# A change to a kernel

A Trainium2 kernel in raw Bass for eight cores. Each change is traced through the code before it is run; then its result is given, and at the end why.

## The inputs

From the reference program:

~~~python
D_MODEL = 1024
BATCH = 8
SEQ = 2048
DEPTH = 1
DEC_BATCH = 128
DEC_SEQ = 1
N_META = 16
CHUNK = 64
HA = 4
DKA = 128
DVA = 128
CONV_A = 4
C_A = 2 * HA * DKA + HA * DVA
HB = 4
DKB = 128
DVB = 256
GATE_RANK = 16
GLA_GATE_NORM = 16.0
D_FF = 2816
CONV_F = 3
EPS = 1e-6
PROJ_SIZES = [HA * DKA, HA * DKA, HA * DVA, HA * DVA, HA, HA,
              HB * DKB, HB * DKB, HB * DVB, HB * DVB, GATE_RANK, D_MODEL, D_MODEL]
D_IN = int(sum(PROJ_SIZES))
def setup_inputs(seed: int = 0) -> dict:
    key = jax.random.key(seed)
    ks = jax.random.split(key, 32)
    nrm = lambda k, s, sc: jax.random.normal(k, s, jnp.float32) * sc
    gain = lambda k, s: 1.0 + 0.01 * jax.random.normal(k, s, jnp.float32)
    dt = jnp.exp(jax.random.uniform(ks[10], (DEPTH, HA), jnp.float32) * (jnp.log(0.1) - jnp.log(1e-3)) + jnp.log(1e-3))
    return {
        'x_prompt': nrm(ks[0], (BATCH, SEQ, D_MODEL), 1.0),
        'x_sample': nrm(ks[1], (DEC_BATCH, DEC_SEQ, D_MODEL), 1.0),
        'state_delta': nrm(ks[2], (DEPTH, DEC_BATCH, HA, DKA, DVA), 0.1),
        'state_delta_conv': nrm(ks[3], (DEPTH, DEC_BATCH, CONV_A - 1, C_A), 1.0),
        'state_gla': nrm(ks[4], (DEPTH, DEC_BATCH, HB, DKB, DVB), 0.1),
        'state_ffn_conv': nrm(ks[5], (DEPTH, DEC_BATCH, CONV_F - 1, D_FF), 1.0),
        'meta_tokens': nrm(ks[6], (N_META, D_MODEL), 1.0),
        'norm_mix': gain(ks[7], (DEPTH, D_MODEL)),
        'w_in': nrm(ks[8], (DEPTH, D_MODEL, D_IN), D_MODEL ** -0.5),
        'w_conv_a': nrm(ks[9], (DEPTH, CONV_A, C_A), CONV_A ** -0.5),
        'a_log': jnp.log(jax.random.uniform(ks[11], (DEPTH, HA), jnp.float32, 1.0, 16.0)),
        'dt_bias': dt + jnp.log(-jnp.expm1(-dt)),
        'w_gk2': nrm(ks[12], (DEPTH, GATE_RANK, HB * DKB), GATE_RANK ** -0.5),
        'b_gk': nrm(ks[13], (DEPTH, HB * DKB), 0.1),
        'onorm_a': gain(ks[14], (DEPTH, DVA)),
        'onorm_b': gain(ks[15], (DEPTH, DVB)),
        'w_a_out': nrm(ks[16], (DEPTH, HA * DVA, D_MODEL), (HA * DVA) ** -0.5),
        'w_b_out': nrm(ks[17], (DEPTH, HB * DVB, D_MODEL), (HB * DVB) ** -0.5),
        'w_o': nrm(ks[18], (DEPTH, D_MODEL, D_MODEL), D_MODEL ** -0.5),
        'norm_ffn': gain(ks[19], (DEPTH, D_MODEL)),
        'w_ffn_in': nrm(ks[20], (DEPTH, D_MODEL, 2 * D_FF), D_MODEL ** -0.5),
        'w_conv_f': nrm(ks[21], (DEPTH, CONV_F, D_FF), CONV_F ** -0.5),
        'b_conv_f': nrm(ks[22], (DEPTH, D_FF), 0.01),
        'w_ffn_out': nrm(ks[23], (DEPTH, D_FF, D_MODEL), D_FF ** -0.5),
        'norm_final': gain(ks[24], (D_MODEL,)),
    }
~~~

## The kernel

This version passes the check below. Parts that the changes do not touch are left out, as marked.

~~~python
import numpy as np
import concourse.bass as bass
import concourse.mybir as mybir
from concourse.bass_utils import run_bass_kernel_spmd
from contextlib import ExitStack
F32 = mybir.dt.float32
BF16 = mybir.dt.bfloat16
AF = mybir.ActivationFunctionType
ALU = mybir.AluOpType
D = 1024
NPC = 2064
NT = 2080
DEC0 = 2064
TILES = [(0, 16)] + [(16 + 128 * i, 128) for i in range(16)] + [(2064, 16)]
# ... lines 15 to 25 left out
        self.top = SB_BASE
# ... lines 27 to 54 left out
IN_SHAPES = {
# ... lines 56 to 61 left out
    "c_ident": [128, 128], "c_tribd": [128, 128], "c_blk": [128, 128], "c_mbig": [128, 128], "c_mneg": [128, 128],
    "c_tris": [128, 128], "c_trisuf": [128, 128], "c_m01": [128, 128], "c_sel": [16, 2048],
}
OUT_SHAPES = {
    "y_p": [2048, D], "y_s": [16, D], "nd_p": [4, 128, 128], "ndc_p": [3, 1536], "ng_p": [4, 128, 256],
    "nfc_p": [2, DFF], "nd_s": [16, 4, 128, 128], "ndc_s": [16, 3, 1536], "ng_s": [16, 4, 128, 256], "nfc_s": [16, 2, DFF],
}
def build():
    nc = bass.Bass("TRN2", target_bir_lowering=False)
    I = {k: nc.dram_tensor(k, v, F32, kind="ExternalInput").ap() for k, v in IN_SHAPES.items()}
    O = {k: nc.dram_tensor(k, v, F32, kind="ExternalOutput").ap() for k, v in OUT_SHAPES.items()}
    pe, act, dve, pool, sp = nc.tensor, nc.scalar, nc.vector, nc.gpsimd, nc.sync
    st = ExitStack()
    with st:
        sb = SbAlloc(nc)
        PB = [st.enter_context(nc.psum_tensor("pb%d" % b, [128, 512], F32)) for b in range(8)]
        stage_sems, n_sem = [], [0]
        def sem(name):
            n_sem[0] += 1
            stage_sems.append(nc.alloc_semaphore(name="%s_%d" % (name, n_sem[0])))
            return stage_sems[-1]
        def stage_end():
            nc.all_engine_barrier()
            nc.clear_and_free_semaphores(stage_sems)
            stage_sems.clear()
            nc.all_engine_barrier()
        def pbf(b):
            return PB[b][:, :].bitcast(BF16)
# ... lines 90 to 93 left out
        def tr(out, in_, ident):
            return pe.transpose(out, in_, ident)
        def af(out, in_, func, **kw):
            return act.activation(out=out, in_=in_, func=func, **kw)
# ... lines 98 to 103 left out
        def stt(out, in0, scalar, in1, op0, op1):
            return dve.scalar_tensor_tensor(out=out, in0=in0, scalar=scalar, in1=in1, op0=op0, op1=op1)
        def bc(col, n):
            return col.unsqueeze(2).broadcast_to([col.shape[0], col.shape[1], n])
        def tiles_upto(c):
            return sum(1 for (a, m) in TILES if a < c)
        def w_in_blk(c0, ncol):
            return I["w_in"][:, c0:c0 + ncol].rearrange("(k p) n -> p k n", p=128)
        cn = {}
        ld_c = sem("ld_c")
        cnames = ["c_ident", "c_tribd", "c_blk", "c_mbig", "c_mneg", "c_tris", "c_trisuf", "c_m01"]
        for k in cnames:
            cn[k] = sb(k, [128, 128], F32)
        ident_f = cn["c_ident"]
        ident_b = sb("ident_b", [128, 128], BF16)
        ones_f = sb("ones_f", [128, 128], F32)
        eps_col = sb("eps_col", [128, 4], F32)
        vec = sb("vecs", [128, 16], F32)
        onA_bc = sb("onA_bc", [128, 128], F32)
        onB_bc = sb("onB_bc", [128, 256], F32)
        oncol = sb("oncol", [128, 4], F32)
        wcaT = sb("wcaT", [128, 12, 4], F32)
        m_x1 = sb.top
        hT = sb("hT", [128, 8, NT], BF16)
        oaT = sb("oaT", [128, 4, NT], BF16)
        m_ob = sb.top
        obT = sb("obT", [128, 8, NT], BF16)
        decqb = sb("decqb", [128, 8, 16], F32)
        m_lr = sb.top
        lrbT = sb("lrbT", [17, NT], F32)
        wgk = sb("wgk", [17, 512], F32)
# ... lines 135 to 179 stand in the diff
            ld_nw, a_sq, a_ln, a_rs, a_ev = sem("ld_nw"), sem("a_sq"), sem("a_ln"), sem("a_rs"), sem("a_ev")
            d_hb, d_ev, p_tr = sem("d_hb"), sem("d_ev"), sem("p_tr")
            hb = [sb("hb%d" % i, [128, D], BF16) for i in range(2)]
            jk = sb("jk", [128, 2, D], BF16)
            nst = sb("nst", [128, 18, 4], F32)
            def sp_norm():
                sp.dma_start(out=wt[:, :], in_=wt_src).then_inc(ld_nw, 16)
                if x_src is None:
                    return
                for ti in range(18):
                    n = TILES[ti][1]
                    if ti >= 2:
                        sp.wait_ge(d_hb, ti - 1)
                    sp.dma_start(out=x_of(ti), in_=x_src(ti)).then_inc(x_in[ti % 2], 16)
            def act_norm():
                for ti in range(18):
                    c0, n = TILES[ti]
                    if x_src is not None:
                        act.wait_ge(x_in[ti % 2], 16 * (ti // 2 + 1))
                    if ti >= 2:
                        act.wait_ge(a_sq, ti - 1)
                    af(jk[0:n, ti % 2, :], x_of(ti), AF.Square, accum_out=nst[0:n, ti, 0:1])
                    af(nst[0:n, ti, 3:4], eps_col[0:n, 0:1], AF.Copy).then_inc(a_sq, 1)
                    act.wait_ge(a_sq, ti + 1)
                    af(nst[0:n, ti, 1:2], nst[0:n, ti, 0:1], AF.Ln, scale=1.0 / D, bias=eps_col[0:n, 0:1]).then_inc(a_ln, 1)
                    act.wait_ge(a_ln, ti + 1)
                    af(nst[0:n, ti, 2:3], nst[0:n, ti, 1:2], AF.Exp, scale=-0.5).then_inc(a_rs, 1)
# ... lines 207 to 209 left out
            def act_ev(ti):
                c0, n = TILES[ti]
                act.wait_ge(p_tr, ti + 1)
                af(dst[:, :, c0:c0 + n], pbf(1).rearrange("p (k c) -> p k c", k=8)[:, :, 0:n], AF.Copy).then_inc(a_ev, 1)
            def dve_norm():
                dve.wait_ge(ld_nw, 16)
                for ti in range(18):
                    c0, n = TILES[ti]
                    dve.wait_ge(a_rs, ti + 1)
                    if ti >= 2:
                        dve.wait_ge(p_tr, ti - 1)
                    stt(hb[ti % 2][0:n, :], x_of(ti), nst[0:n, ti, 2:3], wt[0:n, :], ALU.mult, ALU.mult).then_inc(d_hb, 1)
                    if ti % 2 == 1:
                        dve_ev(ti - 1)
            def dve_ev(ti):
                c0, n = TILES[ti]
                dve.wait_ge(p_tr, ti + 1)
                dve.tensor_copy(out=dst[:, :, c0:c0 + n], in_=pbf(0).rearrange("p (k c) -> p k c", k=8)[:, :, 0:n]).then_inc(d_ev, 1)
            def pe_norm():
                for ti in range(18):
                    n = TILES[ti][1]
                    bk = ti % 2
                    pe.wait_ge(d_hb, ti + 1)
                    if ti >= 2:
                        if bk:
                            pe.wait_ge(a_ev, ti // 2)
                        else:
                            pe.wait_ge(d_ev, ti // 2)
                    for kc in range(8):
                        i = tr(pbf(bk)[:, kc * 128:kc * 128 + n], hb[bk][0:n, kc * 128:(kc + 1) * 128], ident_b[0:n, 0:n])
                    i.then_inc(p_tr, 1)
            sp_norm()
            act_norm()
            dve_norm()
            pe_norm()
        def tile_src(ti):
            if ti == 0:
                return I["meta"][0:16, :]
# ... lines 248 to 259 stand in the diff
        def plan_jobs(parts):
            plan = []
            for n in parts:
                s = wnext[0] % 3
                wnext[0] += 1
                wcount[s] += 16 * n
                plan.append((s, wcount[s]))
            return plan
        def alloc_wsl():
            return [sb("wsl%d" % i, [128, 8, 512], BF16) for i in range(3)]
        kvT = sb("kvT", [128, 8, NT], BF16)
        def qkv(cc, cols):
            return oaT[:, cc, cols] if cc < 4 else kvT[:, cc - 4, cols]
        decq = sb("decq", [128, 12, 16], F32)
        bg_all = sb("bg_all", [128, 18, 8], F32)
        m_delta = sb.top
        lastpre = sb("lastpre", [128, 12, 3], F32)
# ... lines 277 to 282 stand in the diff
        sb.top = m_work
        cv = sb("cv", [128, NT], F32)
        m_work, sb.top = sb.top, m_ob
        sv = [sb("sv%d" % i, [128, NT], F32) for i in range(2)]
        sq = [sb("sq%d" % i, [128, NT], F32) for i in range(2)]
        sb.top = m_work
        rn = [sb("rn%d" % i, [128, 512], F32) for i in range(2)]
# ... lines 290 to 295 stand in the diff
        p_pre, a_pre, g_pre, g_set = sem("p_pre"), sem("a_pre"), sem("g_pre"), sem("g_set")
        d_cvs, d_cv, a_sv, a_sq2 = sem("d_cvs"), sem("d_cv"), sem("a_sv"), sem("a_sq2")
        p_ss, a_lns, a_rn, d_qk = sem("p_ss"), sem("a_lns"), sem("a_rn"), sem("d_qk")
        p_bg, d_bg, p_cvo, d_cvo = sem("p_bg"), sem("d_bg"), sem("p_cvo"), sem("d_cvo")
        def store(eng, out, in_):
            n_out[0] += 16
            return eng.dma_start(out=out, in_=in_).then_inc(st_out, 16)
        def sp_qkv():
            sp.dma_start(out=sdc_sb[:, :, :], in_=I["sdc"][:, :, :]).then_inc(ld_sdc, 16)
            sp.wait_ge(ld_sdc, 16)
            store(sp, O["ndc_s"][:, 0:2, :], sdc_sb[:, 1:3, :])
            sp.wait_ge(d_cvo, 3)
            store(sp, O["ndc_s"][:, 2, :], cvo)
            sp.wait_ge(d_cvo, 6)
            store(sp, O["ndc_p"][:, :], cvo2)
        def pool_qkv():
# ... lines 312 to 319 stand in the diff
                pool.tensor_copy(out=lastpre[:, cc, :], in_=p[:, NPC:3 + NPC])
                pool.tensor_copy(out=decpre[:, cc, :], in_=p[:, 3 + DEC0:3 + NT]).then_inc(g_pre, 1)
                if cc == 5:
                    pool.wait_ge(p_pre, 20)
                    pool.dma_start(out=wsl[wplan[3][0]][:, :, 0:8], in_=w_in_blk(BA, 8)).then_inc(wld[wplan[3][0]], 16)
        def pe_qkv():
            pe.wait_ge(ld_sdc, 16)
            for cc in range(12):
# ... lines 328 to 330 left out
                for r in range(3):
                    i = tr(PB[bk][:, r * 16:r * 16 + 16], sdc_sb[0:16, r, cc * 128:(cc + 1) * 128], ident_f[0:16, 0:16])
                i.then_inc(p_prev, 1)
            def proj(cc):
                slot, target = wplan[cc // 4]
                pe.wait_ge(wld[slot], target)
                for s, (c0, n) in enumerate(SLABS):
# ... lines 338 to 340 left out
                    for kc in range(8):
                        i = mm(PB[idx % 4][:, 0:n], wsl[slot][:, kc, (cc % 4) * 128:(cc % 4 + 1) * 128], hT[:, kc, c0:c0 + n], kc == 0, kc == 7)
# ... lines 343 to 357 left out
            slot, target = wplan[3]
            pe.wait_ge(wld[slot], target)
            for ti in range(18):
                c0, n = TILES[ti]
                for kc in range(8):
                    i = mm(PB[6][0:n, ti * 8:ti * 8 + 8], hT[:, kc, c0:c0 + n], wsl[slot][:, kc, 0:8], kc == 0, kc == 7)
            i.then_inc(p_bg, 1)
            pe.wait_ge(g_pre, 12)
            for cc in range(12):
                if cc % 4 == 0 and cc:
                    pe.wait_ge(d_cvo, cc // 4)
                i = tr(PB[7][0:16, (cc % 4) * 128:(cc % 4) * 128 + 128], decpre[:, cc, :], ident_f[:, :])
                if cc % 4 == 3:
                    i.then_inc(p_cvo, 1)
            for cc in range(12):
                if cc % 4 == 0:
                    pe.wait_ge(d_cvo, 3 + cc // 4)
                i = tr(PB[7][0:3, (cc % 4) * 128:(cc % 4) * 128 + 128], lastpre[:, cc, :], ident_f[:, :])
                if cc % 4 == 3:
                    i.then_inc(p_cvo, 1)
        def act_qkv():
            for cc in range(12):
                act.wait_ge(p_prev, cc + 1)
                af(prevT[:, cc, :, :].rearrange("p a b -> p (a b)"), PB[4 + cc % 2][:, 0:48], AF.Copy).then_inc(a_prev, 1)
            def ev_pre(cc):
                for s, (c0, n) in enumerate(SLABS):
# ... lines 384 to 390 left out
                    af(pre[cc % 2][:, 3 + c0:3 + c0 + n], PB[idx % 4][:, 0:n], AF.Copy).then_inc(a_pre, 1)
            def silu(cc):
# ... lines 393 to 402 left out
                af(sq[cc % 2][:, :], sv[cc % 2][:, :], AF.Square).then_inc(a_sq2, 1)
# ... lines 404 to 406 left out
            for cc in range(12):
                if cc + 2 < 12:
                    ev_pre(cc + 2)
                if cc < 8:
                    for s, (c0, n) in enumerate(SLABS):
# ... lines 412 to 415 left out
                        af(rn[r % 2][:, 0:n], PB[4 + r % 2][:, 0:n], AF.Ln, bias=eps_col[:, 0:1]).then_inc(a_lns, 1)
                        act.wait_ge(a_lns, r + 1)
                        if cc < 4:
                            af(rn[r % 2][:, 0:n], rn[r % 2][:, 0:n], AF.Exp, scale=-0.5, bias=eps_col[:, 1:2]).then_inc(a_rn, 1)
                        else:
                            af(rn[r % 2][:, 0:n], rn[r % 2][:, 0:n], AF.Exp, scale=-0.5).then_inc(a_rn, 1)
                if cc + 1 < 12:
                    silu(cc + 1)
        def dve_qkv():
            def conv(cc):
# ... lines 426 to 432 left out
                ts(cv[:, DEC0:NT], p[:, 3 + DEC0:3 + NT], wcaT[:, cc, 3:4], ALU.mult).then_inc(d_cvs, 1)
# ... lines 434 to 439 left out
            for cc in range(12):
                if cc + 1 < 12:
                    conv(cc + 1)
                if cc < 8:
                    for s, (c0, n) in enumerate(SLABS):
                        r = 5 * cc + s
                        dve.wait_ge(a_rn, r + 1)
                        tt(qkv(cc, slice(c0, c0 + n)), sv[cc % 2][:, c0:c0 + n], rn[r % 2][:, 0:n], ALU.mult).then_inc(d_qk, 1)
# ... lines 448 to 466 left out
        nc.all_engine_barrier()
        sb.top = m_delta
# ... lines 469 to 521 left out
        def act_scalars():
# ... lines 523 to 525 left out
            af(V(32, 36), V(32, 36), AF.Exp).then_inc(s_act, 1)
            act.wait_ge(s_act, 2)
            af(V(32, 36), V(32, 36), AF.Ln, bias=eps_col[:, 2:3]).then_inc(s_act, 1)
            act.wait_ge(s_dve, 3)
            af(V(20, 24), V(12, 16), AF.Exp).then_inc(s_act, 1)
            af(V(24, 28), V(32, 36), AF.Exp).then_inc(s_act, 1)
            act.wait_ge(s_dve, 5)
            af(scd[0:16, 20:24], scd[0:16, 8:12], AF.Exp).then_inc(s_act, 1)
# ... lines 534 to 566 left out
        def pe_scalars():
# ... lines 568 to 570 left out
            mm(PB[1][0:16, 256:260], cn["c_blk"][0:16, 0:16], gall[0:16, 0:4]).then_inc(s_pe, 1)
            pe.wait_ge(s_dve, 7)
            mm(PB[0][:, 0:192], ones_f[0:16, :], dX[0:16, :]).then_inc(s_pe, 1)
        def pool_delta():
            pool.memset(S[:, :, :].rearrange("p h c -> p (h c)"), 0.0)
            pool.memset(Sbf[:, :, :].rearrange("p h c -> p (h c)"), 0.0).then_inc(g_zero, 1)
            pool.dma_start(out=wfl[:, :, :], in_=w_in_blk(QB, 512)).then_inc(ld_fl, 16)
            pool.dma_start(out=wlr[:, :, :], in_=w_in_blk(LRB, 16)).then_inc(ld_lr, 16)
            pool.dma_start(out=wv0[:, :, :], in_=w_in_blk(VB, 512)).then_inc(ld_v0, 16)
            pool.memset(lrbT[:, :], 1.0).then_inc(g_lr, 1)
            hb = dbc[:, 0:64].rearrange("p (h b) -> p h b", h=4)
# ... lines 582 to 603 left out
            def P0_of(t):
# ... lines 605 to 608 left out
                pool.tensor_tensor(out=P[0][0:n, :, 0:n], in0=B[0][0:n, :, 0:n],
                                   in1=ident_b[0:n, 0:n].unsqueeze(1).broadcast_to([n, 4, n]), op=ALU.add).then_inc(g_P0, 1)
            def dec_state(b):
# ... lines 612 to 615 left out
                pool.tensor_tensor(out=Sn[s][:, :, :], in0=Sd[s][:, :, :], in1=bc(hb[:, :, b], 128), op=ALU.mult).then_inc(g_Sg, 1)
# ... lines 617 to 627 left out
            for step in range(-2, 17):
# ... lines 629 to 643 left out
                if step == 5:
                    pool.wait_ge(p_fl, 20)
                    pool.dma_start(out=wfl[:, :, :], in_=w_in_blk(KB, 512)).then_inc(ld_fl, 16)
        def sp_delta():
            sp.dma_start(out=wgk[0:16, :], in_=I["w_gk2"][:, :]).then_inc(ld_gk, 16)
            sp.dma_start(out=wgk[16:17, :], in_=I["b_gk"][0:1, :]).then_inc(ld_gk, 16)
            for b in range(16):
# ... lines 651 to 654 left out
                sp.dma_start(out=Sd[s][:, :, :], in_=I["sd"][b].rearrange("h k v -> k h v")).then_inc(ld_S[s], 16)
# ... lines 656 to 816 left out
        def pe_delta():
            pe_scalars()
            pe.wait_ge(s_dve, 9)
            for step in range(-2, 17):
                R, Q, F, b = step, step + 1, step + 2, step - 1
                rec, inv, first, dec = R >= 0, 0 <= Q < 17, F < 17, b >= 0
# ... lines 823 to 939 left out
        def act_fill(step, place):
# ... lines 941 to 946 left out
            if cc == 8:
                act.wait_ge(g_lr, 1)
                af(lrbT[0:16, c0:c0 + n], PB[7][0:16, 0:n], AF.Copy).then_inc(a_fl, 1)
# ... lines 950 to 952 left out
            af(obT[:, cc, c0:c0 + n], PB[7][:, 0:n], AF.Copy).then_inc(a_fl, 1)
        def act_delta():
            act_scalars()
            for step in range(-2, 17):
                R, Q, F, b = step, step + 1, step + 2, step - 1
                rec, inv, first, dec = R >= 0, 0 <= Q < 17, F < 17, b >= 0
# ... lines 959 to 991 left out
            af(fin[:, 64:128], PB[0][:, 64:128], AF.Ln, scale=1.0 / 128, bias=eps_col[:, 0:1]).then_inc(a_df, 1)
            act.wait_ge(a_df, 1)
            af(fin[:, 64:128], fin[:, 64:128], AF.Exp, scale=-0.5).then_inc(a_df, 1)
# ... lines 995 to 1047 left out
        def dve_S(t, ci):
# ... lines 1049 to 1053 left out
            for h in range(4):
                stt(S[:, h, :], S[:, h, :], col[t % 3][:, ci, h:h + 1], heads(5)[:, h, :], ALU.mult, ALU.add).then_inc(d_S, 1)
# ... lines 1056 to 1063 left out
        def dve_dec_err(b):
            dve.wait_ge(a_ks, b + 1)
            hb = dbc[:, 64:128].rearrange("p (h b) -> p h b", h=4)
            tt(derr[:, b, :], ksq[:, b, :, 1], hb[:, :, b], ALU.mult).then_inc(d_e1, 1)
# ... lines 1068 to 1074 left out
        def dve_delta():
# ... lines 1076 to 1078 left out
            for step in range(-2, 17):
                R, Q, F, b = step, step + 1, step + 2, step - 1
                rec, inv, first, dec = R >= 0, 0 <= Q < 17, F < 17, b >= 0
# ... lines 1082 to 1132 left out
            ts(oaT[:, :, DEC0:NT], hb4(odec[:, :]), oncol[:, 0:1], ALU.mult).then_inc(d_df, 1)
# ... lines 1134 to 1145 left out
        wld, wcount, st_out, n_out = [sem("wld%d" % i) for i in range(3)], [0, 0, 0], sem("st_out"), [0]
        sb.top = m_top
# ... lines 1148 to 1182 left out
        for step in range(-1, 17):
# ... lines 1184 to 1190 left out
        for step in range(-2, 17):
# ... lines 1192 to 1215 left out
        def sp_gla():
            for b in range(16):
# ... lines 1218 to 1221 left out
                sp.dma_start(out=Sg[s][:, :, :], in_=I["sg"][b].rearrange("h k v -> k h v")).then_inc(ld_G[s], 16)
# ... lines 1223 to 1229 left out
        def pool_gla():
            pool.dma_start(out=wv[1][:, :, :], in_=w_in_blk(VB + 512, 512)).then_inc(ld_v1, 16)
            pool.dma_start(out=wza[:, :, :], in_=w_in_blk(ZA, 512)).then_inc(ld_za, 16)
            pool.dma_start(out=wrb[:, :, :], in_=w_in_blk(RB, 1024)).then_inc(ld_rb, 16)
# ... lines 1234 to 1307 left out
        def pe_decv(b, half):
# ... lines 1309 to 1317 left out
            mm(PB[1][:, :], ident_b[0:16, b:b + 1].broadcast_to([16, 128]), vdec[0:16, half * 512:(half + 1) * 512]).then_inc(b_vb, 1)
# ... lines 1319 to 1328 left out
        def pe_fill(f):
# ... lines 1330 to 1333 left out
            if f[0] == "v":
# ... lines 1335 to 1337 left out
                for kc in range(8):
                    j = mm(bank[0:n, 0:512], hT[:, kc, c0:c0 + n], wv[f[2]][:, kc, :], kc == 0, kc == 7)
            else:
# ... lines 1341 to 1347 left out
                for kc in range(8):
                    j = mm(bank[:, 0:n], w[:, kc, cc * 128:(cc + 1) * 128], hT[:, kc, c0:c0 + n], kc == 0, kc == 7)
            j.then_inc(f_p, 1)
        def pe_gate(step, place):
            if (step, place) in gates_at:
                pe_fill(("g", gates_at[(step, place)]))
        def pe_gla():
# ... lines 1355 to 1357 left out
            for step in range(-2, 17):
                R, Q, F, b = step, step + 1, step + 2, step - 1
                rec, prep, first, dec = R >= 0, 0 <= Q < 17, F < 17, b >= 0
# ... lines 1361 to 1370 left out
                if rec:
                    pe_o(R)
                    pe_khv(R, 0)
                pe_gate(step, 0)
                if rec:
# ... lines 1376 to 1379 left out
                if prep:
                    pe_fill(("v", Q, 1))
                    pe_attn(Q)
                if dec:
                    pe_decv(b, 0)
# ... lines 1385 to 1393 stand in the diff
            pe.wait_ge(b_od, 16)
            mm(PB[0][:, 0:64], ones_f[:, :], gfin[:, 0, 0:64])
            for a in range(8):
                i = tr(pbf(1)[:, a * 16:(a + 1) * 16], vdec[0:16, a * 128:(a + 1) * 128], ident_b[0:16, 0:16])
            i.then_inc(b_pf, 1)
# ... lines 1399 to 1406 left out
        def act_lt(t):
# ... lines 1408 to 1412 left out
            af(lt[0:n, :], PB[0][0:n, 0:512], AF.Exp, scale=-1.0).then_inc(b_ez, 1)
            act.wait_ge(b_ez, t + 1)
            af(lt[0:n, :], lt[0:n, :], AF.Ln, bias=eps_col[0:n, 2:3]).then_inc(b_lt, 1)
        def act_sums(t):
# ... lines 1417 to 1423 left out
            af(eE[0:n, :], PB[0][0:n, 0:512], AF.Exp).then_inc(b_eE, 1)
            af(eB[:, :, 0:n], heads(2)[:, :, 0:n], AF.Exp, bias=eps_col[:, 1:2])
            af(eNB[:, :, 0:n], heads(2)[:, :, 0:n], AF.Exp, scale=-1.0)
            af(colb[t % 2][:, :], heads(2)[:, :, n - 1], AF.Exp).then_inc(b_eB, 1)
        def act_Sbb(t):
            act.wait_ge(b_S, 2 * t + 2)
            act.wait_ge(b_o, t + 1)
            af(Sbb[:, :, :], Sb[:, :, :], AF.Copy).then_inc(b_Sbb, 1)
        def act_norm_ob(t):
# ... lines 1433 to 1439 left out
            for h in range(4):
                af(jkb[0:n, h, :], PB[4 + h // 2][0:n, (h % 2) * 256:(h % 2) * 256 + 256], AF.Square, accum_out=w[0:n, h:h + 1])
            af(w[0:n, 12:13], eps_col[0:n, 0:1], AF.Copy).then_inc(b_ss, 1)
            act.wait_ge(b_ss, t + 1)
            af(w[0:n, 4:8], w[0:n, 0:4], AF.Ln, scale=1.0 / 256, bias=eps_col[0:n, 0:1]).then_inc(b_ol, 1)
            act.wait_ge(b_ol, t + 1)
            af(w[0:n, 8:12], w[0:n, 4:8], AF.Exp, scale=-0.5).then_inc(b_or, 1)
        def act_oTb(t):
            c0, n = TILES[t]
            act.wait_ge(b_ot, t + 1)
            af(obT[:, :, c0:c0 + n], pbf(6).rearrange("p (a c) -> p a c", a=8)[:, :, 0:n], AF.Copy).then_inc(b_oT, 1)
        def act_decq(b):
            act.wait_ge(b_qs, b + 1)
            af(odecb[:, :, b], PB[1][:, 0:8], AF.Copy).then_inc(b_od, 1)
        def act_v(t):
# ... lines 1455 to 1460 left out
            af(dst[0:n, 0:512], fill_bank(f)[0:n, 0:512], AF.Copy).then_inc(v_a, 1)
        def act_gate(i):
# ... lines 1463 to 1467 left out
            af(e, fill_bank(("g", i))[:, 0:n], AF.Exp, scale=-1.0).then_inc(f_e, 1)
            act.wait_ge(f_e, i + 1)
            af(e, e, AF.Ln, bias=eps_col[:, 2:3]).then_inc(f_l, 1)
            act.wait_ge(f_l, i + 1)
            af(e, e, AF.Exp, scale=-1.0).then_inc(f_s, 1)
        def act_gate_at(step, place):
            if (step, place) in gates_at:
                act_gate(gates_at[(step, place)])
        def act_gla():
            act.wait_ge(b_pd, 1)
            af(gdec[:, :], PB[1][:, 0:64], AF.Exp, scale=-1.0).then_inc(b_ad, 1)
            act.wait_ge(b_ad, 1)
            af(gdec[:, :], gdec[:, :], AF.Ln, bias=eps_col[:, 2:3]).then_inc(b_ad, 1)
            act.wait_ge(b_ad, 2)
            af(gdec[:, :], gdec[:, :], AF.Exp, scale=-1.0 / 16.0).then_inc(b_ad, 1)
            for step in range(-2, 17):
                R, Q, F, b = step, step + 1, step + 2, step - 1
                rec, prep, first, dec = R >= 0, 0 <= Q < 17, F < 17, b >= 0
# ... lines 1486 to 1492 left out
                if rec:
                    act_norm_ob(R)
                act_gate_at(step, 0)
                if first:
                    act_lt(F)
# ... lines 1498 to 1506 stand in the diff
            af(gfin[:, 1, 0:64], PB[0][:, 0:64], AF.Ln, scale=1.0 / 256, bias=eps_col[:, 0:1]).then_inc(b_ad, 1)
            act.wait_ge(b_ad, 4)
            af(gfin[:, 1, 0:64], gfin[:, 1, 0:64], AF.Exp, scale=-0.5).then_inc(b_ad, 1)
            for i in rest_units:
                act_gate(i)
        def dve_S_b(t, half):
# ... lines 1513 to 1517 left out
            for h in (2 * half, 2 * half + 1):
                i = stt(Sb[:, h, :], Sb[:, h, :], colb[t % 2][:, h:h + 1], PB[6][:, (h % 2) * 256:(h % 2) * 256 + 256], ALU.mult, ALU.add)
            i.then_inc(b_S, 1)
        def dve_khat(t):
# ... lines 1522 to 1525 left out
            tt(khat[t % 2][0:n, :], pbf(1)[0:n, 0:512], eE[0:n, :], ALU.mult).then_inc(b_kh, 1)
# ... lines 1527 to 1535 left out
        def dve_gat(t):
# ... lines 1537 to 1540 left out
            tt(gat[t % 2][0:n, :, 0:n], heads(2)[0:n, :, 0:n],
               cn["c_m01"][0:n, 0:n].unsqueeze(1).broadcast_to([n, 4, n]), ALU.mult).then_inc(b_atm, 1)
        def dve_onb(t):
            n = TILES[t][1]
            dve.wait_ge(b_or, t + 1)
            if t:
                dve.wait_ge(b_ot, t)
            for h in range(4):
                i = stt(onb[0:n, h, :], PB[4 + h // 2][0:n, (h % 2) * 256:(h % 2) * 256 + 256], gsc[0:n, t % 2, 8 + h:9 + h], onB_bc[0:n, :], ALU.mult, ALU.mult)
            i.then_inc(b_on, 1)
# ... lines 1551 to 1584 left out
        def dve_gla():
# ... lines 1586 to 1588 left out
            for step in range(-2, 17):
                R, Q, F, b = step, step + 1, step + 2, step - 1
                rec, prep, first, dec = R >= 0, 0 <= Q < 17, F < 17, b >= 0
# ... lines 1592 to 1596 left out
                    dve_qt(Q)
                if rec:
                    dve_S_b(R, 0)
                    dve_S_b(R, 1)
                dve_gate_at(step, 0)
# ... lines 1602 to 1611 stand in the diff
                dve_gate_at(step, 2)
            dve_gate_o(rest_units[0] - 1)
            hb4 = lambda t: t.rearrange("p (h b) -> p h b", h=4)
            o4 = odecb[:, :, :].rearrange("p (h a) b -> p h a b", h=4)
            f4 = gfin[:, 1, :].rearrange("p (h a b) -> p h a b", h=4, a=2)
# ... lines 1617 to 1620 left out
            tt(f4, pbf(1)[:, 0:128].rearrange("p (h a b) -> p h a b", h=4, a=2), gq[:, :, :].unsqueeze(2).broadcast_to([128, 4, 2, 16]), ALU.mult).then_inc(b_gq, 1)
# ... lines 1622 to 1628 left out
            for h in range(4):
                for half in range(2):
                    i = stt(obT[:, 2 * h + half, DEC0:NT], odecb[:, 2 * h + half, :], oncol[:, 1 + half:2 + half],
# ... lines 1632 to 1649 left out
        wld, wcount, st_out, n_out = [sem("wld%d" % i) for i in range(3)], [0, 0, 0], sem("st_out"), [0]
        sb.top = m_top
        mixT = sb("mixT", [128, 8, NT], BF16)
        m_mix = sb.top
# ... lines 1654 to 1661 left out
        def pool_mix():
            pool.dma_start(out=wa[:, :, :], in_=I["w_a_out"].rearrange("(k p) n -> p k n", p=128)).then_inc(ld_m[0], 16)
            pool.dma_start(out=wga[:, :, :], in_=w_in_blk(GA, 1024)).then_inc(ld_m[1], 16)
            pool.dma_start(out=wb[:, :, :], in_=I["w_b_out"].rearrange("(k p) n -> p k n", p=128)).then_inc(ld_m[2], 16)
            pool.dma_start(out=wgb[:, :, :], in_=w_in_blk(GB, 1024)).then_inc(ld_m[3], 16)
# ... lines 1667 to 1670 left out
        def pe_mix():
            for u, (oc, c0, n) in enumerate(units):
                b0 = 4 * (u % 2)
                ocs = slice(oc * 128, (oc + 1) * 128)
                for k, (w, src, nk) in enumerate(((wa, oaT, 4), (wga, hT, 8), (wb, obT, 8), (wgb, hT, 8))):
# ... lines 1676 to 1682 left out
                    for kc in range(nk):
# ... lines 1684 to 1709 left out
        nc.all_engine_barrier()
        sb.top = m_x1
        x1 = sb("x1", [128, 18, D], F32)
        m_x1end = sb.top
        sb.top = m_mix
# ... lines 1715 to 1717 left out
        def pool_out():
            pool.dma_start(out=wo[:, :, :], in_=I["w_o"].rearrange("(k p) n -> p k n", p=128)).then_inc(ld_o, 16)
        def sp_out():
            for ti in range(18):
                sp.dma_start(out=x1[0:TILES[ti][1], ti, :], in_=tile_src(ti)).then_inc(ld_x, 16)
# ... lines 1723 to 1744 left out
        nc.all_engine_barrier()
        sb.top = m_x1end
# ... lines 1747 to 1751 left out
        nc.all_engine_barrier()
        sb.top = m_h2
# ... lines 1754 to 1761 left out
        def sp_fprep():
            sp.dma_start(out=wcf_sb[0:3, :], in_=I["w_conv_f"][:, :]).then_inc(ld_f, 16)
            sp.dma_start(out=wcf_sb[3:4, :], in_=I["b_conv_f"][0:1, :]).then_inc(ld_f, 16)
            sp.dma_start(out=sfc_sb[:, :, :], in_=I["sfc"][:, :, :]).then_inc(ld_f, 16)
# ... lines 1766 to 1778 left out
        def act_fprep():
            for fc in range(NF):
                act.wait_ge(f_pp, fc + 1)
                af(prevF[:, fc, :, :].rearrange("p a b -> p (a b)"), PB[1 + fc % 2][:, 0:32], AF.Copy).then_inc(f_ap, 1)
# ... lines 1783 to 1790 left out
        nc.all_engine_barrier()
        sb.top = m_ffn
        wsl = alloc_wsl()
# ... lines 1794 to 1830 left out
        wplan, free_at = [], [0, 0, 0]
        before = []
# ... lines 1833 to 1840 left out
        def pool_ffn():
# ... lines 1842 to 1844 left out
            for ji, jb in enumerate(jobs):
# ... lines 1846 to 1848 left out
                if jb[0] == "p":
                    pool.dma_start(out=wsl[s][:, :, 0:256], in_=w_ffn_blk(256 * jb[1], 256)).then_inc(wld[s], 16)
                    pool.dma_start(out=wsl[s][:, :, 256:512], in_=w_ffn_blk(DFF + 256 * jb[1], 256)).then_inc(wld[s], 16)
                else:
                    _, g0, gn, half = jb
                    src = I["w_ffn_out"][g0 * 128:(g0 + gn) * 128, half * 512:(half + 1) * 512].rearrange("(k p) n -> p k n", p=128)
                    pool.dma_start(out=wsl[s][:, 0:gn, :], in_=src).then_inc(wld[s], 16)
        def pe_ffn():
            for i, (ji, it, s, rel, val) in enumerate(groups):
                slot, target = wplan[ji]
                if s == 0:
                    pe.wait_ge(wld[slot], target)
# ... lines 1861 to 1875 left out
        def act_ffn():
            def evict_u(fc):
# ... lines 1878 to 1881 left out
                for s, (c0, n) in enumerate(SLABS):
# ... lines 1883 to 1887 left out
                    af(preF[fc % 2][:, 2 + c0:2 + c0 + n], PB[i % NB][:, 0:n], AF.Copy).then_inc(f_pre, 1)
# ... lines 1889 to 1902 left out
            for ti in range(1, 18):
# ... lines 1904 to 1910 left out
                af(fst[0:n, ti, 3:4], eps_col[0:n, 0:1], AF.Copy).then_inc(f_sq, 1)
                act.wait_ge(f_sq, ti)
                af(fst[0:n, ti, 1:2], fst[0:n, ti, 0:1], AF.Ln, scale=1.0 / D, bias=eps_col[0:n, 0:1]).then_inc(f_ln, 1)
                act.wait_ge(f_ln, ti)
                af(fst[0:n, ti, 2:3], fst[0:n, ti, 1:2], AF.Exp, scale=-0.5).then_inc(f_rs, 1)
# ... lines 1916 to 1959 left out
        def dve_final(ti):
# ... lines 1961 to 1966 left out
            stt(preF[ti % 2][0:n, 0:D], x1[0:n, ti, :], fst[0:n, ti, 2:3], nfin[0:n, :], ALU.mult, ALU.mult).then_inc(f_y, 1)
        def sp_ffn():
            sp.dma_start(out=nfin[:, :], in_=I["norm_final"][0:1, :].partition_broadcast(128)).then_inc(ld_nf, 16)
            for ti in range(1, 18):
# ... lines 1971 to 1973 left out
                sp.dma_start(out=dst, in_=preF[ti % 2][0:n, 0:D]).then_inc(st_y[ti % 2], 16)
# ... lines 1975 to 1981 left out
        nc.all_engine_barrier()
        sb.top = m_ffn
# ... lines 1984 to 1986 left out
        def pe_tail():
            for fc in range(NF):
# ... lines 1989 to 1993 left out
                tr(PB[bk + 1][0:2, 0:128], lastF[:, fc, :], ident_f[:, :]).then_inc(t_p, 1)
# ... lines 1995 to 1998 left out
        def act_tail():
            for fc in range(NF):
                act.wait_ge(t_p, fc + 1)
                af(fo2[0:2, fc * 128:(fc + 1) * 128], PB[5 + 2 * (fc % 2)][0:2, 0:128], AF.Copy).then_inc(t_a, 1)
# ... lines 2003 to 2012 left out
        nc.all_engine_barrier()
# ... lines 2014 to 2029 left out
def kernel(**inp):
# ... lines 2031 to 2040 left out
    R = res.results
# ... lines 2042 to 2053 left out
~~~

## The check

Each version is built for the chip and then run in the instruction-level simulator with its race detector on. The run must end, and the outputs must be finite and agree with the reference within bounds. A version can fail by a data race, a semaphore race, a deadlock, NaN or inf, wrong values, a read of memory that it has not written, or a refusal by the build. The simulator fills memory that was never written with NaN and refuses most reads of bytes that still belong to an earlier tile. The race detector takes semaphore waits and drains, with what follows from them, as order. Queue order serves between TensorE's matmuls and transposes, except in the row-tile case below; on another engine it does not order a compute instruction's write after an earlier compute instruction's read, whatever the distance. It also counts as data races, when nothing orders them, two engines on one PSUM bank and 32-partition quadrant, reads included; two matmuls from different row tiles of one tiling mode into one bank and quadrant; and two Pool instructions in which different Q7 cores both read or both write the same 16 partitions, the cores being counted from each operand's start partition. A wait on an engine's compute instruction covers its earlier compute instructions. Most reads of SBUF or PSUM bytes last written under another tensor's name are refused, padding included.

## Change 1, to the kernel above

~~~diff
--- before.py
+++ after.py
@@ -135,45 +135,40 @@
         wv0 = sb("wv0", [128, 8, 512], BF16)
         m_top = sb.top
         wca_sb = sb("wca_sb", [4, 1536], F32)
-        n_ld_c = 15
+        n_ld_c = 14
+        ld_id, d_id, g_cst = sem("ld_id"), sem("d_id"), sem("g_cst")
         p_wca, d_ini, a_ini = sem("p_wca"), sem("d_ini"), sem("a_ini")
-        def sp_consts():
-            for k in cnames:
-                sp.dma_start(out=cn[k][:, :], in_=I[k][:, :]).then_inc(ld_c, 16)
-            sp.dma_start(out=vec[:, 0:4], in_=I["dt_bias"][0:1, :].partition_broadcast(128)).then_inc(ld_c, 16)
-            sp.dma_start(out=vec[:, 4:8], in_=I["a_log"][0:1, :].partition_broadcast(128)).then_inc(ld_c, 16)
-            sp.dma_start(out=wca_sb[:, :], in_=I["w_conv_a"][:, :]).then_inc(ld_c, 16)
-            sp.dma_start(out=onA_bc[:, :], in_=I["onorm_a"][0:1, :].partition_broadcast(128)).then_inc(ld_c, 16)
-            sp.dma_start(out=onB_bc[:, :], in_=I["onorm_b"][0:1, :].partition_broadcast(128)).then_inc(ld_c, 16)
+        def act_load_consts():
+            for k in cnames[1:]:
+                act.dma_start(out=cn[k][:, :], in_=I[k][:, :]).then_inc(ld_c, 16)
+            act.dma_start(out=vec[:, 0:4], in_=I["dt_bias"][0:1, :].partition_broadcast(128)).then_inc(ld_c, 16)
+            act.dma_start(out=vec[:, 4:8], in_=I["a_log"][0:1, :].partition_broadcast(128)).then_inc(ld_c, 16)
+            act.dma_start(out=wca_sb[:, :], in_=I["w_conv_a"][:, :]).then_inc(ld_c, 16)
+            act.dma_start(out=onA_bc[:, :], in_=I["onorm_a"][0:1, :].partition_broadcast(128)).then_inc(ld_c, 16)
+            act.dma_start(out=onB_bc[:, :], in_=I["onorm_b"][0:1, :].partition_broadcast(128)).then_inc(ld_c, 16)
             with nc.allow_non_contiguous_dma(reason="tiny column loads"):
-                sp.dma_start(out=oncol[:, 0:1], in_=I["onorm_a"].rearrange("o d -> d o")).then_inc(ld_c, 16)
-                sp.dma_start(out=oncol[:, 1:3], in_=I["onorm_b"].rearrange("o (c d) -> d (o c)", c=2)).then_inc(ld_c, 16)
+                act.dma_start(out=oncol[:, 0:1], in_=I["onorm_a"].rearrange("o d -> d o")).then_inc(ld_c, 16)
+                act.dma_start(out=oncol[:, 1:3], in_=I["onorm_b"].rearrange("o (c d) -> d (o c)", c=2)).then_inc(ld_c, 16)
         def pool_consts():
             pool.memset(ones_f[:, :], 1.0)
             pool.memset(eps_col[:, 0:1], EPS)
             pool.memset(eps_col[:, 1:2], float(np.log(128.0 ** -0.5)))
             pool.memset(eps_col[:, 2:3], 1.0)
+            pool.memset(nst[:, :, :].rearrange("p a b -> p (a b)"), 1.0).then_inc(g_cst, 1)
         def pe_consts():
             pe.wait_ge(ld_c, 16 * n_ld_c)
             for cc in range(12):
-                i = tr(PB[0][:, cc * 4:cc * 4 + 4], wca_sb[0:4, cc * 128:(cc + 1) * 128], ident_f[0:4, 0:4])
+                i = tr(PB[5][:, cc * 4:cc * 4 + 4], wca_sb[0:4, cc * 128:(cc + 1) * 128], ident_f[0:4, 0:4])
             i.then_inc(p_wca, 1)
         def act_consts():
             act.wait_ge(ld_c, 16 * n_ld_c)
             af(vec[:, 4:8], vec[:, 4:8], AF.Exp).then_inc(a_ini, 1)
         def dve_consts():
             dve.wait_ge(ld_c, 16 * n_ld_c)
-            dve.tensor_copy(out=ident_b[:, :], in_=ident_f[:, :])
             dve.wait_ge(a_ini, 1)
             ts(vec[:, 4:8], vec[:, 4:8], -1.0, ALU.mult)
             dve.wait_ge(p_wca, 1)
-            dve.tensor_copy(out=wcaT[:, :, :].rearrange("p a b -> p (a b)"), in_=PB[0][:, 0:48]).then_inc(d_ini, 1)
-        sp_consts()
-        pool_consts()
-        pe_consts()
-        act_consts()
-        dve_consts()
-        nc.all_engine_barrier()
+            dve.tensor_copy(out=wcaT[:, :, :].rearrange("p a b -> p (a b)"), in_=PB[5][:, 0:48]).then_inc(d_ini, 1)
         sb.top = m_top
         def norm_stage(dst, wt, wt_src, x_of, x_src):
             x_in = [sem("x_in%d" % i) for i in range(2)]
@@ -248,12 +243,6 @@
             if ti == 17:
                 return I["xs"][0:16, :]
             return I["xp"][128 * (ti - 1):128 * ti, :]
-        nw_bc = sb("nw_bc", [128, D], F32)
-        xst = [sb("xst%d" % i, [128, D], F32) for i in range(2)]
-        norm_stage( hT, nw_bc, I["norm_mix"][0:1, :].partition_broadcast(128),
-                   lambda ti: xst[ti % 2][0:TILES[ti][1], :], tile_src)
-        nc.all_engine_barrier()
-        sb.top = m_top
         wld = [sem("wld%d" % i) for i in range(3)]
         wcount = [0, 0, 0]
         wnext = [0]
@@ -277,6 +266,7 @@
         decpre = sb("decpre", [128, 12, 16], F32)
         prevT = sb("prevT", [128, 12, 3, 16], F32)
         wsl = alloc_wsl()
+        m_norm = sb.top
         m_work, sb.top = sb.top, m_lr
         pre = [sb("pre%d" % i, [128, 3 + NT], F32) for i in range(2)]
         assert sb.top <= m_top
@@ -290,6 +280,93 @@
         sdc_sb = sb("sdc_sb", [16, 3, 1536], F32)
         cvo, cvo2 = sdc_sb[0:16, 0, :], sdc_sb[0:3, 1, :]
         wplan = plan_jobs([1, 1, 1, 1])
+        def pool_w_qkv():
+            for g in range(3):
+                pool.dma_start(out=wsl[wplan[g][0]][:, :, :], in_=w_in_blk(g * 512, 512)).then_inc(wld[wplan[g][0]], 16)
+        sb.top = m_norm
+        NX = 6
+        nw_bc = sb("nw_bc", [128, D], F32)
+        xst = [sb("xst%d" % i, [128, D], F32) for i in range(NX)]
+        hb = [sb("hb%d" % i, [128, D], BF16) for i in range(3)]
+        jk = sb("jk", [128, 2, D], BF16)
+        nst = sb("nst", [128, 18, 4], F32)
+        x_in = [sem("x_in%d" % i) for i in range(NX)]
+        ld_nw, a_sq, a_ln, a_rs, a_ev = sem("ld_nw"), sem("a_sq"), sem("a_ln"), sem("a_rs"), sem("a_ev")
+        d_hb, d_ev, p_tr = sem("d_hb"), sem("d_ev"), sem("p_tr")
+        def sp_norm1():
+            for ti in range(18):
+                if ti == 2:
+                    sp.dma_start(out=ident_f[:, :], in_=I["c_ident"][:, :]).then_inc(ld_id, 16)
+                    sp.dma_start(out=nw_bc[:, :], in_=I["norm_mix"][0:1, :].partition_broadcast(128)).then_inc(ld_nw, 16)
+                if ti >= NX:
+                    sp.wait_ge(d_hb, ti - NX + 1)
+                sp.dma_start(out=xst[ti % NX][0:TILES[ti][1], :], in_=tile_src(ti)).then_inc(x_in[ti % NX], 16)
+        def n_ev(ti, of_act):
+            return sum(1 for t in range(ti + 1) if (t % 3 == 2) == of_act)
+        def ev_norm1(ti):
+            c0, n = TILES[ti]
+            src = pbf(ti % 4).rearrange("p (k c) -> p k c", k=8)[:, :, 0:n]
+            if ti % 3 == 2:
+                act.wait_ge(p_tr, ti + 1)
+                af(hT[:, :, c0:c0 + n], src, AF.Copy).then_inc(a_ev, 1)
+            else:
+                dve.wait_ge(p_tr, ti + 1)
+                dve.tensor_copy(out=hT[:, :, c0:c0 + n], in_=src).then_inc(d_ev, 1)
+        def act_norm1():
+            act.wait_ge(g_cst, 1)
+            for g in range(6):
+                for ti in range(3 * g, 3 * g + 3):
+                    n = TILES[ti][1]
+                    act.wait_ge(x_in[ti % NX], 16 * (ti // NX + 1))
+                    if ti >= 2:
+                        act.wait_ge(a_sq, ti - 1)
+                    af(jk[0:n, ti % 2, :], xst[ti % NX][0:n, :], AF.Square, accum_out=nst[0:n, ti, 0:1])
+                    af(nst[0:n, ti, 3:4], eps_col[0:n, 0:1], AF.Copy).then_inc(a_sq, 1)
+                act.wait_ge(a_sq, 3 * g + 3)
+                gs = slice(3 * g, 3 * g + 3)
+                af(nst[:, gs, 1:2], nst[:, gs, 0:1], AF.Ln, scale=1.0 / D, bias=eps_col[:, 0:1]).then_inc(a_ln, 1)
+                act.wait_ge(a_ln, g + 1)
+                af(nst[:, gs, 2:3], nst[:, gs, 1:2], AF.Exp, scale=-0.5).then_inc(a_rs, 1)
+                if g:
+                    ev_norm1(3 * g - 1)
+            ev_norm1(17)
+        def dve_norm1():
+            dve.wait_ge(ld_id, 16)
+            dve.tensor_copy(out=ident_b[:, :], in_=ident_f[:, :]).then_inc(d_id, 1)
+            dve.wait_ge(ld_nw, 16)
+            for ti in range(18):
+                n = TILES[ti][1]
+                if ti % 3 == 0:
+                    dve.wait_ge(a_rs, ti // 3 + 1)
+                if ti >= 3:
+                    dve.wait_ge(p_tr, ti - 2)
+                stt(hb[ti % 3][0:n, :], xst[ti % NX][0:n, :], nst[0:n, ti, 2:3], nw_bc[0:n, :], ALU.mult, ALU.mult).then_inc(d_hb, 1)
+                if ti >= 2 and (ti - 2) % 3 < 2:
+                    ev_norm1(ti - 2)
+            ev_norm1(16)
+        def pe_norm1():
+            pe.wait_ge(d_id, 1)
+            for ti in range(18):
+                n = TILES[ti][1]
+                pe.wait_ge(d_hb, ti + 1)
+                if ti >= 4:
+                    of_act = (ti - 4) % 3 == 2
+                    pe.wait_ge(a_ev if of_act else d_ev, n_ev(ti - 4, of_act))
+                for kc in range(8):
+                    i = tr(pbf(ti % 4)[:, kc * 128:kc * 128 + n], hb[ti % 3][0:n, kc * 128:(kc + 1) * 128], ident_b[0:n, 0:n])
+                i.then_inc(p_tr, 1)
+        sp_norm1()
+        pool_consts()
+        pool_w_qkv()
+        act_load_consts()
+        act_norm1()
+        dve_norm1()
+        pe_norm1()
+        pe_consts()
+        act_consts()
+        dve_consts()
+        nc.all_engine_barrier()
+        sb.top = m_top
         ld_sdc, st_out = sem("ld_sdc"), sem("st_out")
         n_out = [0]
         p_prev, a_prev = sem("p_prev"), sem("a_prev")
@@ -312,8 +389,6 @@
             for i in range(2):
                 pool.memset(pre[i][:, 0:3], 0.0)
             pool.memset(bg_all[:, :, :].rearrange("p a b -> p (a b)"), 0.0).then_inc(g_set, 1)
-            for g in range(3):
-                pool.dma_start(out=wsl[wplan[g][0]][:, :, :], in_=w_in_blk(g * 512, 512)).then_inc(wld[wplan[g][0]], 16)
             for cc in range(12):
                 p = pre[cc % 2]
                 pool.wait_ge(a_pre, 5 * cc + 5)
@@ -1385,9 +1460,9 @@
                 pe_gate(step, 1)
                 if dec:
                     pe_decv(b, 1)
-                pe_gate(step, 2)
                 if rec:
                     pe_oTb(R)
+                pe_gate(step, 2)
                 if dec:
                     pe_decq(b)
             pe.wait_ge(b_fi, 1)
@@ -1498,9 +1573,9 @@
                 if rec:
                     act_Sbb(R)
                 act_gate_at(step, 1)
-                act_gate_at(step, 2)
                 if rec:
                     act_oTb(R)
+                act_gate_at(step, 2)
                 if dec:
                     act_decq(b)
             act.wait_ge(b_pf, 2)
@@ -1602,10 +1677,10 @@
                 if prep:
                     dve_v(Q)
                     dve_gat(Q)
+                if rec:
+                    dve_onb(R)
                 if dec:
                     dve_decv(b, 0)
-                if rec:
-                    dve_onb(R)
                 dve_gate_at(step, 1)
                 if dec:
                     dve_decv(b, 1)
~~~

### Trace

1. Hunks in order.
- Constants: the loads move from SP to the ACT queue without `c_ident`; `n_ld_c` goes 15 to 14; new semaphores `ld_id`, `d_id`, `g_cst`; `nst` is memset; the `w_conv_a` transposes move from bank 0 to bank 5; the calls and a barrier are removed.
- Norm call: the `norm_stage` call for `hT` and its barrier go.
- Mark: `m_norm` is taken after `wsl`.
- New first norm: `pool_w_qkv`, six `xst`, three `hb`, banks 0-3, groups of three tiles; one barrier afterwards.
- `pool_qkv`: its three weight loads go.
- GLA: `pe_oTb`/`act_oTb` come before gate place 2; `dve_onb` comes before `dve_decv(b, 0)`.

2. Load count. `cnames[1:]` is 7, `vec` 2, `wca_sb`, `onA_bc`, `onB_bc` 3, `oncol` 2: 14, so 16*14 is met only when all have landed. All waiters want the total. The loads are plain fp32 copies, legal on the ACT queue.

3. Who covers `ident_f` now that `ld_c` does not? DVE waits `ld_id` 16, copies to `ident_b` and raises `d_id`; `pe_norm1` opens with `pe.wait_ge(d_id, 1)`, and `pe_consts` follows on PE. The fp32 identity is therefore ordered before the bank 5 transposes.

4. Space. In bytes per partition: constants 8*512 + 256 + 512 + 16 + 64 + 512 + 1024 + 16 + 192 = 6688. `hT` 33280, `oaT` 16640, `obT` 33280, `decqb` 512, `lrbT` 8320, `wgk` 2048, `wv0` 8192 give `m_top` = 108960. `kvT` 33280, `decq` 768, `bg_all` 576, `lastpre` 144, `decpre` 768, `prevT` 2304, `wsl` 24576 give `m_norm` = 171376. The norm adds 4096 + 6*4096 + 3*2048 + 4096 + 288 = 39200, ending at 210576 above `SB_BASE`. The Trainium skill's SBUF page leaves about 208 KiB usable, so about 2200 remain if the base is at the start of the usable range. `SB_BASE` and the limit test are left out; a few roundings do not use up about 2200. It fits on this reading, with some risk.

5. Overlaps. `wca_sb` lies at `m_top`, 6144 bytes, under `kvT`; the norm buffers start at `m_norm`, and `wsl` lies beyond `kvT`. Nothing writes `kvT` before the barrier. `cv`, `rn` and `sdc_sb` now share bytes with `nw_bc` and `xst`. Could one be read under the old name? `sdc_sb` is loaded whole and waited by `ld_sdc`; `rn[...][:, 0:n]` is written by Ln before it is read; the printed last piece of `cv` covers DEC0:NT, the rest being in left-out lines. The barrier separates the two uses. `sb.top = m_top` afterwards matters only to later allocations, and `sb.top = m_delta` resets it; the printed lines between the two show none.

6. `nst`. Ln takes all 128 partitions of `nst[:, gs, 0:1]`, while tiles 0 and 17 write 16 rows. Are the other 112 rows NaN? The Pool memset puts 1.0 everywhere, its `g_cst` also covers the `eps_col` memsets before it, and `act.wait_ge(g_cst, 1)` precedes everything in `act_norm1`. Ln(1/1024 + EPS) is finite. Columns 0 of the group are ordered by `a_sq` 3g+3, Exp by `a_ln` g+1, DVE by `a_rs`.

7. `xst` slots. Tile 6 reuses slot 0: SP waits `d_hb` 1. DVE's read of tile 0 followed `a_rs` 1, which follows the Squares of tiles 0-2, so both readers are done. Tile 17 uses slot 5 and waits `d_hb` 12, i.e. tile 11. Semaphore values: tile 6 wants 32 on `x_in[0]`, tile 17 wants 48 on `x_in[5]`; one load per slot is in flight. DVE never waits `x_in`, but `a_rs` carries it; `nw_bc` has `ld_nw`.

8. `hb` and `jk`. DVE tile 3 rewrites `hb[0]` after `p_tr` 1 (tile 0 read); tile 17 rewrites `hb[2]` after `p_tr` 15 (tile 14). `jk[ti % 2]` at tile 2 waits `a_sq` 1, covering tile 0's Square. Both close.

9. Banks and evictions. ACT evicts 2, 5, 8, 11, 14 inside the loop (g=1..5) and 17 after. DVE evicts 0 at ti=2, 1 at ti=3, none at ti=4, 3 at ti=5, ... 15 at ti=17, then 16. All 18 tiles occur once, each engine in ascending order. PE tile 4 waits `d_ev` 1 (tile 0); tile 6 waits `a_ev` n_ev(2, True) = 1; tile 9 waits `a_ev` 2 (tile 5); tile 17 waits `d_ev` n_ev(13, False) = 10, tiles 0,1,3,4,6,7,9,10,12,13. A bank therefore has one user at a time. A 16-wide tile writes and reads columns 0:16 of each 128; pairs are even and aligned, as the PSUM page asks of 2-byte transposes.

10. Can the four engines block in a circle? ACT group 2 needs tile 8, which needs `d_hb` 3, needing only `a_rs` 1. ACT's eviction of 2 needs `p_tr` 3, hence `d_hb` 3, with no bank wait. ACT's eviction of 5 needs PE tile 5, which needs DVE's eviction of 1, made at ti=3 after `a_rs` 2, already issued. In general ACT evicting 3g-1 needs DVE's eviction of 3g-5, made at ti=3g-3, for which `a_rs` g+1 was raised by group g beforehand. DVE at ti=6 evicts 4, needing PE tile 4, which needs the eviction of 0. At the end DVE evicts 16, needing PE tile 16, which waits the eviction of 12; ACT evicts 17, whose PE tile waits the eviction of 13. No circle appears.

11. Tail and prefetch. `pe_consts` writes bank 5, unused by the norm; DVE reads it after `p_wca`; ACT's Exp of `vec` waits `ld_c` and DVE's multiply waits `a_ini`. `wplan` slots are 0, 1, 2, 0; the first three loads hit fresh `wsl` and PE waits `wld`. The fourth reuses slot 0 after `p_pre` 20, as before. No semaphore clear is printed between. Only a plain barrier stands there, so in-flight loads stay counted.

12. Rebinding. `hb`, `nst`, `p_tr` now exist in `build`; `norm_stage` and `pool_delta` bind their own, and the new functions are called at once, so later rebinding has no effect.

13. GLA, DVE. `dve_onb(R)` waits `b_or` R+1, produced by `act_norm_ob(R)` before gate place 0, and `b_ot` R from the previous step's `pe_oTb`. Neither needs `dve_decv(b, 0)`, so advancing it adds no printed circle. `b_on` stops covering `dve_decv(b, 0)`: does PE lean on that for bank 1? `pe_decv(b, 1)`, which rewrites bank 1, precedes `pe_oTb` in both orders, so its protection came from elsewhere; its waits are in left-out lines. `b_on` still covers `dve_S_b(R, 1)`, so bank 6 is read before `pe_oTb` writes it.

14. GLA, PE and ACT. Both swap oTb and gate place 2 alike: PE oTb then gate, ACT oTb then gate, and DVE serves `dve_onb` before either. `act_oTb` needs only `b_ot`. The fill bank waits are left out, but gates keep their mutual order on every engine.

15. Weighing. No fault was found in printed lines. The riskiest new access is the full-partition Ln over `nst`, closed by `act.wait_ge(g_cst, 1)`; the rotation of banks 0-3 comes next, closed by `pe.wait_ge(a_ev if of_act else d_ev, n_ev(ti - 4, of_act))`. Remaining doubt lies in the space margin and the hidden GLA waits. The forecast is a pass.

Verdict before the run: it passes the check (chance of passing: 85 in 100).

### Result

The version passed the check. It also gave the right result on a Trainium2 chip.

## Why change 1 passed

A near version produced NaN or inf:

~~~text
NonfiniteError: pb0 has 9 nan elements, 0.006866455078125%
~~~

From that version to this one:

~~~diff
--- before.py
+++ after.py
@@ -159,5 +159,5 @@
             pe.wait_ge(ld_c, 16 * n_ld_c)
             for cc in range(12):
-                i = tr(PB[0][:, cc * 4:cc * 4 + 4], wca_sb[0:4, cc * 128:(cc + 1) * 128], ident_f[0:4, 0:4])
+                i = tr(PB[5][:, cc * 4:cc * 4 + 4], wca_sb[0:4, cc * 128:(cc + 1) * 128], ident_f[0:4, 0:4])
             i.then_inc(p_wca, 1)
         def act_consts():
@@ -169,5 +169,5 @@
             ts(vec[:, 4:8], vec[:, 4:8], -1.0, ALU.mult)
             dve.wait_ge(p_wca, 1)
-            dve.tensor_copy(out=wcaT[:, :, :].rearrange("p a b -> p (a b)"), in_=PB[0][:, 0:48]).then_inc(d_ini, 1)
+            dve.tensor_copy(out=wcaT[:, :, :].rearrange("p a b -> p (a b)"), in_=PB[5][:, 0:48]).then_inc(d_ini, 1)
         sb.top = m_top
         def norm_stage(dst, wt, wt_src, x_of, x_src):
~~~

The weakest place is the tail after the norm. `pe_consts()` now follows `pe_norm1()` with no barrier, and its only wait is `pe.wait_ge(ld_c, 16 * n_ld_c)`, which says nothing about DVE.

Tile 16 uses bank 16 % 4 = 0, and DVE evicts it last, in `ev_norm1(16)`, after `p_tr` 17. PE goes on to tile 17 and then to the `w_conv_a` transposes. No wait after tile 16's transposes covers that eviction: tile 17 waits `d_ev` 10, which ends at tile 13. With `PB[5]` the writes land in a bank that the norm, on banks 0-3, never uses. DVE reads it after `p_wca`, and the barrier follows.

The near version differs only in `PB[0]`, so PE could overwrite tile 16 before or while DVE read it. The message names `pb0` but no pair. Its 9 elements at 0.006866% make 131072 = 128 × 8 × 128, the size of tile 16's bf16 read. So DVE likely read fp32 words as bf16 halves, some of which decode as NaN.

The rule comes from the code: no semaphore orders that write after the read. The PSUM page also makes a TensorE write beside a VectorE read of one bank and quadrant a collision. The near version's effect on a chip: not run. In the starting kernel, bank 0 was freed by the barrier before the norm.

The trace in hindsight. Step 11 decided it: "`pe_consts` writes bank 5, unused by the norm". It did not say what bank 0 would have met, namely tile 16's unawaited eviction; step 15 ranks other accesses as riskiest.

One false count, in step 10: "made at ti=3g-3, for which `a_rs` g+1". At ti = 3g-3 DVE waits `a_rs` g, as the step's own case of tile 5 (g=2, `a_rs` 2) shows. The conclusion stands, since that count is raised earlier still.

Step 4 rested on the left-out `SB_BASE` and limit, steps 5, 13 and 14 partly on left-out lines. The result settles the space, the reused bytes in the simulator, and the GLA order there; the chip run gave the right result.

To carry over. When a setup stage is moved behind a pipelined stage and the barrier between them goes, check that each PSUM bank it writes is either unused by that pipeline or guarded by a wait for the last eviction.
